# A change to a kernel

A Trainium2 kernel in raw Bass. Each change is traced through the code before it is run; then its result is given, and at the end why.

## The inputs

From the reference program:

~~~python
D_MODEL = 2048
BATCH = 1
SEQ = 256
DEPTH = 1
N_META = 16
Q_BLOCK = 128
HEAD_DIM = 128
FOX_HEADS = 6
FOX_W = FOX_HEADS * HEAD_DIM
DIFF_HEADS = 4
DIFF_QK = 64
DIFF_V = 128
DIFF_W = DIFF_HEADS * DIFF_V
CONV_CH = 768
CONV_WIDTH = 31
MIX_W = FOX_W + DIFF_W + CONV_CH
D_FF = 5632
FFN_CONV = 3
EPS = 1e-6
SUBLN_EPS = 1e-5
FOX_SCALE = HEAD_DIM ** -0.5
DIFF_SCALE = DIFF_QK ** -0.5
O_FQ = 0
O_FK = O_FQ + FOX_W
O_FV = O_FK + FOX_W
O_FF = O_FV + FOX_W
O_DQ = O_FF + FOX_HEADS
O_DK = O_DQ + DIFF_HEADS * 2 * DIFF_QK
O_DV = O_DK + DIFF_HEADS * 2 * DIFF_QK
O_CG = O_DV + DIFF_W
N_IN = O_CG + 2 * CONV_CH
CHUNK = 64
ROPE_THETA = 500000.0
NEG_INF = -1e30
N_BRANCHES = 2
MLA_HEADS = 8
MLA_NOPE = 128
MLA_ROPE = 64
MLA_V = 128
MLA_Q_RANK = 512
MLA_KV_RANK = 256
DSA_HEADS = 8
DSA_KV_HEADS = 2
DSA_GROUP = DSA_HEADS // DSA_KV_HEADS
DSA_HEAD_DIM = 128
DSA_ROT = DSA_HEAD_DIM // 4
IDX_HEADS = 16
IDX_DIM = 64
IDX_ROT = IDX_DIM // 4
DSA_TOPK_MAX = 256
PEER_HEADS = 8
def setup_inputs(seed=0):
    out = dict(first_inputs(seed))
    for name, value in second_inputs(seed + 1).items():
        if name != "x":
            out[name + "_2"] = value
    return out
def setup_inputs(seed=0):
    import zlib
    import numpy as np
    out = dict(_drawn_inputs(seed))
    spreads = {}
    factors = {'ln_b': 3.564,
     'norm_mix_g_2': 5.789,
     'mla_q_norm_g_2': 8.0,
     'mla_kv_norm_g_2': 8.0,
     'norm_ffn_g_2': 26.897,
     'norm_final_g_2': 31.453}
    for name, (base, spread) in spreads.items():
        noise = np.random.default_rng([zlib.crc32(name.encode()), seed]).standard_normal(out[name].shape)
        drawn = base * np.exp(spread * noise) if base else spread * noise
        out[name] = __import__('jax').numpy.asarray(drawn.astype(out[name].dtype))
    for name, factor in factors.items():
        out[name] = (out[name] * factor).astype(out[name].dtype)
    return out
~~~

## The kernel

This version passes the check below. Parts that the changes do not touch are left out, as marked.

~~~python
import math
from contextlib import ExitStack
import numpy as np
import concourse.bass as bass
from concourse import mybir
F32 = mybir.dt.float32
F32R = mybir.dt.float32r
BF16 = mybir.dt.bfloat16
U32 = mybir.dt.uint32
I32 = mybir.dt.int32
ALU = mybir.AluOpType
ACT = mybir.ActivationFunctionType
AX = mybir.AxisListType
D = 2048
KT = 16
# ... lines 16 to 64 left out
def _sides3():
    at = [[] for _ in range(3 * 128 + 8)]
# ... lines 67 to 103 left out
READS = [slot for slot, steps in enumerate(SIDES3) for name, _ in steps if name == "hot_read"]
# ... lines 105 to 108 left out
MAPS = [2 if k == "d" else 1 for k, _ in UNITS]
# ... lines 110 to 117 left out
PLAN = []
# ... lines 119 to 132 left out
PLAN += [("out2", m, c) for m in range(16) for c in range(2)]
PLAN += [("wq", m, c) for m in range(8) for c in range(2)]
PLAN += [("U", j, c) for j in range(JB) for c in range(2)]
for _j in range(JB, 128):
    PLAN += [("U", _j, 0), ("U", _j, 1), ("V", _j - JB, 0)]
PLAN += [("V", j, 0) for j in range(128 - JB, 128)]
PLAN += [("V", j, 1) for j in range(128)]
AT = {key: i for i, key in enumerate(PLAN)}
NCH = len(PLAN)
I1, O1, GU, DN = AT["in1", 0, 0], AT["out1", 0, 0], AT["guk", 0, 0], AT["down", 0, 0]
assert I1 == 0
I2, BA, O2, WQ, U0 = AT["in2k", 0, 0], AT["ba", 0, 0], AT["out2", 0, 0], AT["wq", 0, 0], AT["U", 0, 0]
V1 = AT["V", 0, 1]
PIECE = {AT["V", 10 + 2 * n, 1]: n for n in range(12)}
UEND = [AT["U", j, 1] - U0 for j in range(128)]
UAT = {slot + 1: j for j, slot in enumerate(UEND)}
DONE = [sum(e <= slot + 1 for e in READS) for slot in UEND]
JH = sum(n == 0 for n in DONE)
TILES_DONE = [sum(slot + 1 < e for slot in UEND) for e in READS]
def cols(i):
    name, m, c = PLAN[i]
    if name in ("guk", "in2k"):
        return 128 * ROWS
    if name == "svw":
        return WV * SVW[m][1]
    return FT * 128 - 5 * CH if name == "down" and c == 5 else CH
def shift(i):
    name, m, _ = PLAN[i]
    return 4 * (m % 16) if name in ("in1", "out1") else 4 * (m // 2 % 16) if name == "gu" and m % 2 == 0 else 0
# ... lines 162 to 171 stand in the diff
    at = [[] for _ in range(GU)]
    cost = [1.14] * GU
    def put(slot, name, a, us=0.0):
        at[slot].append((name, a))
        cost[slot] += us
    for m, (kind, h) in enumerate(TILES1):
        cost[read_slot(m)] += 0.36
        if kind == "cg":
            put(read_slot(m) + 1, "gated", h, 0.36)
    for i in range(3):
        put(8 + i, "const", i, 0.5)
    put(read_slot(TILES1.index(("ff", 0))) + 2, "forget", 0, 1.6)
    for u, (kind, h) in enumerate(UNITS):
        b, d = read_slot(VTILE[u]), MAPS[u] - 1
        if not d:
            put(b - 2, "bias", u)
        put(b - 1, "score", u)
        if d:
            put(b, "other", u)
        put(b + d, "max", u, 0.6 * MAPS[u])
        put(b + d, "exp", u)
        put(b + 1 + d, "inv", u, 0.35 if not d else 1.0)
        put(b + 1 + d, "scale", u)
        if d:
            put(b + 3, "blend", u, 0.85)
        put(b + 2, "vturn", u)
        put(b + 3, "vcopy", u)
        put(b + 2 + 2 * d, "turn", u)
        put(b + 3 + 2 * d, "tcopy", u)
# ... lines 201 to 232 left out
def _sidesg():
    at = [[] for _ in range(DN - GU + 8)]
# ... lines 235 to 248 left out
def before(sides, slot, name):
    return sum(n == name for steps in sides[:slot] for n, _ in steps)
# ... lines 251 to 253 left out
def _sides2():
    at = [[] for _ in range(NS2 + 8)]
# ... lines 256 to 333 left out
COPIED = [m for _, m in order2("copy")]
# ... lines 335 to 339 left out
UPS = []
# ... lines 341 to 358 left out
def build(nc, A, out):
    top = ExitStack()
    def new(name):
        return top.enter_context(nc.semaphore(f"s_{name}"))
# ... lines 363 to 367 left out
    ones = alloc(top, "ones", [128, 128])
    iota = alloc(top, "iota", [128, 128])
# ... lines 370 to 379 left out
    ps = [top.enter_context(nc.psum_tensor(f"ps{i}", [128, 512], F32)) for i in range(8)]
# ... lines 381 to 383 left out
    ht = alloc(hscope, "ht", [128, KT, T1])
# ... lines 385 to 405 left out
    hq = [[alloc(mix, f"hq{b}_{i}", [128, T1]) for i in range(3)] for b in range(2)]
# ... lines 407 to 493 left out
    kf = carve(256, "p (q n) -> p q n", q=2)
    sel = carve(384, "p (q n) -> p q n", q=3)
    gsum = carve(8)
    spare = [w[:, i, CH:CH + 128] for w in (wh, wl) for i in range(SN)]
    spare += [x[:, PAD_X[3] + KT * S + 128 * i:PAD_X[3] + KT * S + 128 * i + 128] for x in xbuf for i in range(2)]
    hots = [(a, oh[:, i, :]) for i, a in enumerate(spare)]
    hots += [(par[:, 256 * i:256 * i + 128], par[:, 256 * i + 128:256 * i + 256]) for i in range(NPAR // 256)]
    hots += [(ident[:], par[:, NPAR // 256 * 256:NPAR // 256 * 256 + 128])]
    NHOT = len(hots)
    fin = flatG[:, 0:2 * D].rearrange("p (q d) -> p q d", q=2)
    gain = flatG[:, 2 * D:3 * D]
    squares = flatG[:, 3 * D:5 * D].rearrange("p (q d) -> p q d", q=2)
    ssum = flatG[:, 5 * D:5 * D + 8].rearrange("p (q i) -> p q i", q=2)
    rs_fin = flatG[:, 5 * D + 8:5 * D + 10]
    picked = [tmp[:, n, :] for n in range(3)]
    cmean = tmp[:, 4, 0:TQ]
    def normed_at(half, norm, k, c0, n):
        if norm >= 2:
            o = PAD_X[norm] + S * k + c0
            return xbuf[half][:, o:o + n]
        if half and k >= TAIL:
            o = PAD_E[norm] + XROW * (k - TAIL) + c0
            return x_end[norm][:, o:o + n]
        o = PAD_X[norm] + XROW * (KT * half + k) + c0
        return xw[:, o:o + n]
    def row_at(w, i, r):
        o = 128 * r + shift(i)
        return w[:, i % SN, o:o + 128]
    def part_at(w, i):
        return w[:, i % SN, shift(i):shift(i) + cols(i)]
# ... lines 524 to 531 stand in the diff
    hi, lo, gemm = new("hi"), new("lo"), new("gemm")
    xhi, xlo = new("xhi"), new("xlo")
    ms_sq, ms_add, ms_mm, ms, ms_rt, rs = new("ms_sq"), new("ms_add"), new("ms_mm"), new("ms"), new("ms_rt"), new("rs")
    s_own = {e: new(f"own_{e}") for e in "vsg"}
    s_const = new("const")
    ev1, sig, fgz, fge, negc_ok, cmask_ok, lam_sum, lam_exp, lam_ok = [
        new(n) for n in ("ev1", "sig", "fgz", "fge", "negc", "cmask", "lam_sum", "lam_exp", "lam")]
    cv_acc, cv_mm, cv_mean, cv_dif, cv_sq, cv_var, cv_rt, cv_unit, cv_act, cv_h, cv_l = [
        new(n) for n in ("cv_acc", "cv_mm", "cv_mean", "cv_dif", "cv_sq", "cv_var", "cv_rt", "cv_unit", "cv_act",
                         "cv_h", "cv_l")]
    score, rowmax, expd, inv_ok, vturn, vtok_ok, scaled, normed, turn, pt_a, mixed, y_a, y_v, sub_y, sub_h, sub_l = [
        new(n) for n in ("score", "rowmax", "expd", "inv", "vturn", "vtok", "scaled", "normed", "turn", "pt_a", "mixed", "y_a", "y_v",
                         "sub_y", "sub_h", "sub_l")]
    o_sq, o_ev, o_add, res_v = new("o_sq"), new("o_ev"), new("o_add"), new("res_v")
    ev_gu, gu_t, gu_c, gu_s, gu_m, gu_h, gu_l = [new(n) for n in ("ev_gu", "gu_t", "gu_c", "gu_s", "gu_m", "gu_h", "gu_l")]
    ev2, src, upm, up, rope_p, spread, roped, lat_sq, lat_v, lat_h, lat_l, tab_a, tab, made2, rcol_t, sv_ok = [
        new(n) for n in ("ev2", "src", "upm", "up", "rope_p", "spread", "roped", "lat_sq", "lat_v", "lat_h", "lat_l", "tab_a",
                         "tab", "made2", "rcol_t", "sv")]
    idx_s, idx_r, idx_w, chosen = new("idx_s"), new("idx_r"), new("idx_w"), new("chosen")
    score2, rowmax2, expd2, inv2, normed2, turn2, pt2_ok, mixed2, o_h, o_l, lat_add = [
        new(n) for n in ("score2", "rowmax2", "expd2", "inv2", "normed2", "turn2", "pt2", "mixed2", "o_h", "o_l", "lat_add")]
    gsig, ev_b, mg_z, mg_h, mg_l, res2 = [new(n) for n in ("gsig", "ev_b", "mg_z", "mg_h", "mg_l", "res2")]
    qp_ok, x2_t, x2, sim, sim_a, soft_v, soft_a, place_ok, pick_t, pick = [
        new(n) for n in ("qp", "x2_t", "x2", "sim", "sim_a", "soft_v", "soft_a", "place", "pick_t", "pick")]
    ev_u, gelu, coef, one_a, one_g, one_v, two, hot_mm, g_v, g_a, c_h, c_l = [
        new(n) for n in ("ev_u", "gelu", "coef", "one_a", "one_g", "one_v", "two", "hot_mm", "g_v", "g_a", "c_h", "c_l")]
    v_part, f_add, f_sq, f_ms, f_rt, f_rs, f_out, f_outv = [
        new(n) for n in ("v_part", "f_add", "f_sq", "f_ms", "f_rt", "f_rs", "f_out", "f_outv")]
    block = top.enter_context(nc.Block())
    class Own:
# ... lines 562 to 582 left out
            yield n, src, pexp[0:nq, s, o:o + nk], stat[0:nq, e:e + 1], stat[0:nq, e + 1:e + 2]
    def unit2(u):
        bs, bt = ps[3 + u % 2], ps[5]
        return bs, bt, p2[:, u % 2, :], pt2[:, u % 2, :], st2[:, u % 2, :]
    def source2(x):
        return sqs[WAITING.index(x) % 4]
    def source_free(e, x):
        n = WAITING.index(x) - 4
        if n >= 0:
            e.wait_ge(roped, ROPED.index(("dup", 1) if WAITING[n] == "ki" else WAITING[n]) + 1)
    def rotation(x):
        if isinstance(x, tuple):
            return 0, cst[:, 0, :], snt[:, 0, :], qr[:, x[1], :]
        kind, h = TILES2[x]
        if kind == "iq":
            return 2, cosr[:, 1, :], sinr[:, 1, :], iqs[h % 4]
        return 1, cosr[:, 0, :], sinr[:, 0, :], sk[:, h, :] if kind == "sk" else dq[h]
    def mixed_at(u):
        return ps[3 + u % 2][:, 0:S]
    def relu_at(h, c0=0, n=384):
        return gate[:, 6:12, :].rearrange("p a t -> p (a t)")[:, 384 * (h % 4) + c0:384 * (h % 4) + c0 + n]
    def u_place(j):
        return ps[j % 4][:, 0:S]
    def acc(half, qt, b):
        return ps[4 - 4 * half + 2 * qt + b]
    @block.sync
    def _(y):
        def load(i):
            if i >= RN:
                j = i - RN
# ... lines 613 to 629 stand in the diff
                y.dma_start(posi, A["pos"]).then_inc(d_pos, 16)
                y.dma_start(freq[:, 0:3], A["freq"]).then_inc(d_frq, 16)
            if i == I2 + 5:
                y.wait_ge(rs, RMS.index("post2") + 1)
                y.dma_start(perm[:], A["perm"]).then_inc(d_prm, 16)
                y.dma_start(kmask[:], A["chunk"]).then_inc(d_km, 16)
            if i == WQ + 6:
                y.wait_ge(res2, 16)
                y.dma_start(skt, A["peer_sub_keys_2"]).then_inc(d_skt, 16)
            if i == U0 + 6:
                y.wait_ge(x2, 8)
                y.dma_start(spill, x2t).then_inc(d_spill, 16)
            if i in PIECE:
                n = PIECE[i]
                if n == 0:
                    y.wait_ge(d_spill, 16)
                y.wait_ge(c_l, 128 + 2 * n + 2)
                c = slice(512 * (n % 4), 512 * (n % 4) + 512)
                if n < 8:
                    y.dma_start(fin[:, n // 4, c], spill[:, n // 4, c]).then_inc(d_re, 16)
                else:
                    y.dma_start(gain[:, c], A["g_final"][:, c]).then_inc(d_gf, 16)
            load(i)
        for qt in range(2):
            y.wait_ge(f_out, qt + 1)
            y.dma_start(out[128 * qt:128 * qt + 128, 0:CH], fin[:, qt, 0:CH]).then_inc(d_out[2 * qt], 16)
            y.wait_ge(f_outv, qt + 1)
            y.dma_start(out[128 * qt:128 * qt + 128, CH:2 * CH], fin[:, qt, CH:2 * CH]).then_inc(d_out[2 * qt + 1], 16)
        for n in range(4):
            y.wait_ge(d_out[n], 16)
    @block.tensor
    def _(t):
        def three(o, lh, ll, rh, rl, start, stop):
# ... lines 663 to 668 stand in the diff
            taken(i)
            for k in range(k0, k0 + n):
                if ready:
                    ready(k)
                last = three(o, row_at(wh, i, k - k0), row_at(wl, i, k - k0), *rhs(k), start and k == k0, stop and k == k0 + n - 1)
            last.then_inc(gemm, 1)
        def halves(norm, T, c0=0):
            return lambda k: (normed_at(0, norm, k, c0, T), normed_at(1, norm, k, c0, T))
        def pair(i0, outs, rhs, norm):
            for part in PAIR:
                for i, k in part:
                    n = i0 + i + 2 * (k // 8)
                    if k % 8 == 0:
                        taken(n)
                    if i == 0:
                        t.wait_ge(xlo, 16 * norm + k + 1)
                    last = three(outs[i], row_at(wh, n, k % 8), row_at(wl, n, k % 8), *rhs[i](k), k == 0, k == 15)
                    if k % 8 == 7:
                        last.then_inc(gemm, 1)
        def mean_squares(o, xs):
            for i, x in enumerate(xs):
                last = t.matmul(o, ones[:], x, start=i == 0, stop=i == len(xs) - 1)
            last.then_inc(ms_mm, 1)
        o1 = [ps[m if m < 4 else (m - 4) % 3][:, 0:T1] for m in range(N1)]
        x1 = halves(0, T1)
        def score_1(u, s, slot):
            kind, h = UNITS[u]
            qT, kT, _ = hq[u % 2]
            if s == 0:
                score_free(u, slot)
            elif u:
                t.wait_ge(pt_a, u)
            rows = slice(0, 128) if kind == "f" else slice(64 * s, 64 * s + 64)
            for n, dst, _, _, _ in view1(u, s):
                c, nq, nk, o = BLK[n]
                t.matmul(dst, qT[rows, c:c + nq], kT[rows, 0:nk], start=True, stop=False)
                if kind == "f":
                    t.matmul(dst, gate_q[:, c:c + nq], gate_h[:, h % 2, 0:nk], start=False, stop=False)
                last = t.matmul(dst[:, nk - nq:nk], identb[0:nq, 0:nq], cmask[0:nq, 0:nq], start=False, stop=True)
            last.then_inc(score, 1)
        def score_free(u, slot):
# ... lines 710 to 716 stand in the diff
            if before(SIDES1, slot, "mean"):
                t.wait_ge(cv_mean, 1)
            if u:
                t.wait_ge(expd, 3 * MAP0[u])
            subs = before(SIDES1, slot, "sub_sum")
            if subs:
                t.wait_ge(ms, RMS.index(f"d{subs - 1}") + 1)
        def vturn_1(u):
            t.wait_ge(ev1, VTILE[u] + 1)
            if u:
                if MAPS[u - 1] == 2:
                    t.wait_ge(y_a, u)
                else:
                    t.wait_ge(y_v, u)
            for i, (k0, kn) in enumerate(KTL):
                last = t.transpose(ps[7][0:kn, 128 * i:128 * i + 128], hq[u % 2][2][:, k0:k0 + kn], ident[:])
            last.then_inc(vturn, 1)
        def turn_1(u, slot):
            if MAPS[u] == 2:
                t.wait_ge(normed, u + 1)
            else:
                t.wait_ge(scaled, u + 1)
            if u:
                t.wait_ge(pt_a, u)
            if before(SIDES1, slot, "var"):
                t.wait_ge(cv_var, 1)
            t.transpose(ps[5][0:16, 0:16], pexp[0:16, 0, 0:16], ident[0:16, 0:16])
            t.transpose(ps[5][:, 16:144], pexp[:, 0, 16:144], ident[:])
            t.transpose(ps[5][:, 144:272], pexp[:, 0, 160:288], ident[:])
# ... lines 746 to 750 left out
            t.wait_ge(pt_a, u + 1)
            o = ps[7]
            t.matmul(o[:, 0:272], vtok[:, 0, :], ptr[:, 0, :], start=True, stop=False)
            t.matmul(o[:, 16:272], vtok[:, 1, :], ptr[:, 1, 0:256], start=False, stop=False)
            t.matmul(o[:, 144:272], vtok[0:16, 2, :], ptr[0:16, 2, 0:128], start=False, stop=True).then_inc(mixed, 1)
        def conv_sums(b, src):
            for i in range(CV):
                last = t.matmul(ps[b][:, 0:TQ], ones[:], src[:, i, 0:TQ], start=i == 0, stop=i == CV - 1)
            last.then_inc(cv_mm, 1)
        def side_1(name, a, slot):
            if name == "score":
                score_1(a, 0, slot)
            elif name == "other":
                score_1(a, 1, slot)
            elif name == "vturn":
                vturn_1(a)
            elif name == "turn":
                turn_1(a, slot)
            elif name == "mix":
                mix_1(a)
            elif name == "sub_sum":
                t.wait_ge(y_v, a + 1)
                t.wait_ge(expd, 3 * MAP0[before(SIDES1, slot + 1, "score")])
                mean_squares(ps[3][:, 0:TQ], [tmp[:, 1, 0:TQ]])
            elif name == "mean":
                t.wait_ge(cv_acc, 1)
                t.wait_ge(ms, RMS.index(f"d{DIF - 1}") + 1)
                t.wait_ge(expd, 3 * MAP0[before(SIDES1, slot + 1, "score")])
                conv_sums(3, cacc)
            elif name == "var":
# ... lines 781 to 786 stand in the diff
                t.wait_ge(s_const, 1)
                t.wait_ge(ms_add, 1)
                mean_squares(ps[7][:, 0:T1], [sq1[:, 0, :], sq1[:, 1, :]])
            m, c = slot // 2, slot % 2
            if c == 0 and m >= 4:
                t.wait_ge(ev1, m - 3 if m < 7 else m - 2)
            chunk(slot, o1[m], 8 * c, 8, x1, c == 0, c == 1)
            for name, a in SIDES1[slot]:
                side_1(name, a, slot)
        def mixed_ready(k):
            kind, h = YROWS[k]
            if kind == "f":
                t.wait_ge(y_v, DIF + h + 1)
            elif kind == "d":
                t.wait_ge(sub_l, h + 1)
            else:
                t.wait_ge(cv_l, h + 1)
        for slot in range(O1, GU):
            _, m, c = PLAN[slot]
            if c == 0:
                if m < 3:
                    t.wait_ge(ev1, N1 - 2 + m)
                elif m == 3:
                    t.wait_ge(expd, 3 * (MAP0[-1] + MAPS[-1]))
                    t.wait_ge(cv_mean, 1)
                elif m == 5:
                    t.wait_ge(pt_a, NU)
                elif m >= FIRST:
                    t.wait_ge(o_ev, m - FIRST + 1)
            chunk(slot, ps[m % FIRST][:, 0:TQ], 8 * c, 8, lambda k: (yh[:, k, :], yl[:, k, :]), c == 0, c == 1,
                  mixed_ready if m == 0 else None)
            for name, a in SIDES1[slot]:
                side_1(name, a, slot)
# ... lines 820 to 825 stand in the diff
            for k in range(KT):
                taken(i0 + k)
                t.wait_ge(xlo, 16 * norm + k + 1)
                for n in range(ROWS):
                    last = three(outs[n], row_at(wh, i0 + k, n), row_at(wl, i0 + k, n), *rhs[n % 2](k), k == 0, k == KT - 1)
                last.then_inc(gemm, 1)
                if k == KT - 2:
                    t.wait_ge(ms_add, norm + 1)
                    mean_squares(ps[7][:, 0:T], [rows[:, 0, 0:T], rows[:, 1, 0:T]])
        xg = [halves(1, TQ), halves(1, S, HALO)]
        t.wait_ge(o_ev, 16)
        by_rows(GU, [og(n) for n in range(ROWS)], xg, 1, mt, TQ)
        for n in range(ROWS, 2 * FT):
            if n == 7:
                t.wait_ge(ms, RMS.index("x2") + 1)
            else:
                t.wait_ge(ev_gu, READG.index(n - 8) + 1)
            for c in range(2):
                chunk(AT["gu", n, c], og(n), 8 * c, 8, xg[n % 2], c == 0, c == 1)
        for m in range(16):
            if m < 4:
                t.wait_ge(ev_gu, READG.index(2 * FT - 8 + m) + 1)
            else:
                t.wait_ge(o_ev, 16 + m - 3)
            for c in range(6):
                chunk(DN + 6 * m + c, ps[m % 4][:, 0:S], 8 * c, 8 if c < 5 else 4, lambda k: (ah[:, k, :], al[:, k, :]),
                      c == 0, c == 5, (lambda k: t.wait_ge(gu_l, k + 1)) if m == 0 else None)
# ... lines 853 to 858 stand in the diff
            if kind == "up":
                t.wait_ge(up, a + 1)
            elif kind == "sv":
                t.wait_ge(sv_ok, a + 1)
            else:
                t.wait_ge(ev2, READ2.index(key) + 1)
        def free2(key):
            if key == ("in2", 0):
                t.wait_ge(ms, RMS.index("x3") + 1)
            elif HELD2[key]:
                read_out(HELD2[key])
        def free7(x):
            n = SPREAD.index(x)
            if n == 0:
                read_out(("in2", 0))
            else:
                t.wait_ge(spread, n)
        def rope_2(x):
            if isinstance(x, tuple):
                t.wait_ge(up, 8 + x[1] + 1)
            else:
                t.wait_ge(src, COPIED.index(x) + 1)
            if x == 0:
                t.wait_ge(d_prm, 16)
            free7(x)
            t.matmul(ps[7][:, 0:S], perm[:, rotation(x)[0], :], source2(x), start=True, stop=True).then_inc(rope_p, 1)
        def dup_2(i):
            t.wait_ge(ev2, READ2.index(("row", 6)) + 1)
            free7((("dup", i), 0))
            for part in range(2):
# ... lines 889 to 935 left out
        def turn_2(u):
            _, bt, pw, _, _ = unit2(u)
# ... lines 938 to 973 left out
        def up_chunk(i):
            name, c, _ = PLAN[i]
# ... lines 976 to 979 left out
            for n in tiles:
                _, _, j, per = UPS[n]
# ... lines 982 to 1050 left out
        def by_token(m):
# ... lines 1052 to 1054 left out
            for i in range(4):
                last = t.transpose(ps[4 + m % 3][:, 128 * i:128 * i + 128],
                                   ht[:, k0 + i, NM + 128 * qt:NM + 128 * qt + 128], ident[:])
# ... lines 1058 to 1144 left out
    def _(v):
        own = Own("v")
        def cut(i):
# ... lines 1148 to 1153 left out
        def low_row(norm, k, c0, T, gain_name):
            v.wait_ge(xhi, 16 * norm + k + 1)
            v.scalar_tensor_tensor(normed_at(1, norm, k, 0, T), ht[:, k, c0:c0 + T], pc(gain_name, k),
# ... lines 1157 to 1175 left out
        def post_row(k, mt_, T, c0):
            v.tensor_tensor(mt_[:, k, 0:T], mt_[:, k, 0:T], tmp[:, 4, 0:T], ALU.mult).then_inc(own.up(), 1)
            v.wait_ge(own.sem, own.n)
            v.tensor_tensor(ht[:, k, c0:c0 + T], ht[:, k, c0:c0 + T], mt_[:, k, 0:T], ALU.add).then_inc(res_v, 1)
        for what, k in RAMP1:
            if what == "x":
                if k == 0:
                    v.wait_ge(d_par0, 16)
                low_row(0, k, 0, T1, "g_pre_mix")
            else:
                cut(I1 + k)
# ... lines 1187 to 1189 left out
        def constants(i):
            if i == 0:
                v.wait_ge(d_cm, 16)
                v.tensor_copy(cmask[:], cmask32[:]).then_inc(cmask_ok, 1)
                v.wait_ge(d_par, 16)
# ... lines 1195 to 1228 left out
        def forget():
# ... lines 1230 to 1235 left out
            v.wait_ge(s_const, 5)
            v.tensor_tensor_scan(gate_q[0:6, :], ones[0:6, 0:1].to_broadcast([6, T1]), z, 0.0, ALU.mult,
# ... lines 1238 to 1289 left out
        def taps(items):
            if items[0] == (0, 0):
                v.wait_ge(d_par, 16)
                v.wait_ge(s_const, 3)
# ... lines 1294 to 1353 left out
        for slot in range(4, GU):
            if slot < 8:
                cut(slot + 2)
# ... lines 1357 to 1363 left out
            if slot >= 8:
                cut(slot + 2)
        inverse_root("post1", ps[7][:, 0:TQ], D, EPS, tmp[:, 4, 0:TQ])
        def ramp(i0, norm, mt_, T, c0, gain_name, name, dst):
# ... lines 1368 to 1373 left out
            for k in range(KT):
                cut(i0 + k + 2)
# ... lines 1376 to 1412 left out
        for slot in range(KT, DN - GU):
            for name, f in SIDESG[slot]:
                side_g(name, f)
            cut(GU + slot + 2)
# ... lines 1417 to 1443 left out
        for i in range(DN, I2):
# ... lines 1445 to 1448 left out
            cut(i + 2)
# ... lines 1450 to 1456 left out
        def cos_2(x):
            kind, c, _, dst = rotation(x)
# ... lines 1459 to 1473 left out
        def sin_2(x):
            _, _, s_, dst = rotation(x)
# ... lines 1476 to 1595 left out
        for slot in range(KT, len(SIDES2)):
            for name, a in SIDES2[slot]:
                side_2(name, a)
            if slot < NS2:
                cut(I2 + slot + 2)
        for n in range(32):
            m, i = n // 2, n % 2
            cut(BA + n + 2)
# ... lines 1604 to 1612 left out
        for m in range(16):
            cut(O2 + 2 * m + 2)
            cut(O2 + 2 * m + 3)
            whole(O2 + 2 * m + 1)
            v.tensor_tensor(ht[:, m, NM:T1], ht[:, m, NM:T1], ps[m % 4][:, 0:S], ALU.add).then_inc(res2, 1)
# ... lines 1618 to 1622 left out
        for slot in range(16):
            cut(WQ + slot + 2)
# ... lines 1625 to 1675 left out
                v.tensor_copy(f16[:, q, :, :], x16[:, q, :, :]).then_inc(own.up(), 1)
            for h in (2 * i, 2 * i + 1):
                va = v16[:, q, 2 * h, :].unsqueeze(2).to_broadcast([128, 16, 16])
                vb = v16[:, q, 2 * h + 1, :].unsqueeze(1).to_broadcast([128, 16, 16])
                v.tensor_tensor(cand[:, h, :].rearrange("p (a b) -> p a b", a=16), va, vb, ALU.add).then_inc(own.up(), 1)
            top16_begin(("cand", q, i), rows)
        def soft_3(q, part):
            gw = sel[:, 2, :].rearrange("p (h s) -> p h s", h=8)
            if part == 0:
                if q:
                    v.wait_ge(pick_t, 1)
                after(own.n)
                v.tensor_tensor(gw, tv[:, q, :, :], tv[:, q, :, 0:1].to_broadcast([128, 8, 16]),
                                ALU.subtract).then_inc(soft_v, 1)
                return
            v.wait_ge(soft_a, q + 1)
            v.tensor_reduce(gsum, gw, AX.X, ALU.add).then_inc(own.up(), 1)
            after(own.n)
            v.reciprocal(gsum, gsum).then_inc(own.up(), 1)
            after(own.n)
            v.tensor_tensor(gw, gw, gsum.unsqueeze(2).to_broadcast([128, 8, 16]), ALU.mult).then_inc(own.up(), 1)
        def place_3(q, i, part):
            xs = f16[:, q, :, :].rearrange("p (h two) k -> p h two k", two=2)[:, :, i, :]
            after(own.n)
            if part == 0:
                if i == 0:
                    pv = tp[:, q, :, :].rearrange("p h s -> p (h s)")
                    v.tensor_scalar(tpi[:, 0, :], pv, 4, None, ALU.logical_shift_right).then_inc(own.up(), 1)
                    v.tensor_scalar(tpi[:, 1, :], pv, 15, None, ALU.bitwise_and).then_inc(own.up(), 1)
# ... lines 1705 to 1711 stand in the diff
            elif part == 1:
                for h in range(8):
                    ev = eq[:, 16 * h:16 * h + 16, :]
                    v.tensor_tensor(ev, ev, xs[:, h, :].unsqueeze(1).to_broadcast([128, 16, 16]),
                                    ALU.mult).then_inc(own.up(), 1)
            else:
                v.tensor_reduce(sel[:, i, :], eq, AX.X, ALU.add).then_inc(place_ok, 1)
                v.wait_ge(place_ok, 2 * q + i + 1)
        def hot_3(n):
            if n == 0:
                v.wait_ge(pick, 2)
            for tk in range(4 * n, 4 * n + 4):
                if tk >= NHOT:
                    v.wait_ge(hot_mm, tk - NHOT + 1)
                v.tensor_scalar(hots[tk % NHOT][1], iota[:], picked[1][:, tk:tk + 1], picked[2][:, tk:tk + 1], ALU.is_equal,
                                ALU.mult).then_inc(two, 1)
                if WHO[tk % 8] == "D":
                    v.tensor_scalar(hots[tk % NHOT][0], iota[:], picked[0][:, tk:tk + 1], None,
                                    ALU.is_equal).then_inc(one_v, 1)
        def hot_read(n):
            k = TILES_DONE[n]
            v.wait_ge(gelu, k)
            v.wait_ge(hot_mm, 4 * n + 4)
            pv = ps[5 + n % 3][:].rearrange("p (t i) -> p i t", t=4)
            v.tensor_tensor(G[:, 0:k, 4 * n:4 * n + 4], G[:, 0:k, 4 * n:4 * n + 4], pv[:, 0:k, :], ALU.mult).then_inc(g_v, 1)
        def side_3(name, a):
            if name == "top":
                top_3(*a)
            elif name == "cand":
# ... lines 1741 to 1766 left out
        for i in range(U0, V1):
# ... lines 1768 to 1776 left out
            cut(i + 2)
# ... lines 1778 to 1781 left out
        for j in range(128):
            if j < 127:
                coef_low(128 + j + 1)
            cut(V1 + j + 2)
# ... lines 1786 to 1801 left out
            r = rs_fin[:, qt:qt + 1]
            y = fin[:, qt, CH:2 * CH]
            v.wait_ge(f_sq, 4 + 2 * qt + 2)
            v.tensor_reduce(r, ssum[:, qt, :], AX.X, ALU.add).then_inc(own.up(), 1)
            v.wait_ge(own.sem, own.n)
            v.tensor_scalar(r, r, 1.0 / D, EPS, ALU.mult, ALU.add).then_inc(f_ms, 1)
            v.wait_ge(f_rt, qt + 1)
            v.reciprocal(r, r).then_inc(f_rs, 1)
            v.wait_ge(f_rs, qt + 1)
            v.scalar_tensor_tensor(y, y, r, gain[:, CH:2 * CH], ALU.mult, ALU.mult).then_inc(f_outv, 1)
    @block.scalar
    def _(s):
        own = Own("s")
        def cut(i):
            if i >= NCH:
                return
            s.wait_ge(d_w[i % RN], 16 * (i // RN + 1))
            if i >= SN:
                s.wait_ge(gemm, i - SN + 1)
            s.copy(part_at(wh, i), raw[:, i % RN, 0:cols(i)]).then_inc(hi, 1)
        def whole(i):
            s.wait_ge(gemm, i + 1)
        def high_row(norm, k, c0, T, gain_name):
            s.activation(normed_at(0, norm, k, 0, T), ht[:, k, c0:c0 + T], ACT.Copy, scale=pc(gain_name, k)).then_inc(xhi, 1)
        def squares_of(sq_, c0, T, i):
            s.activation(sq_[:, 4 * i:4 * i + 4, 0:T], ht[:, 4 * i:4 * i + 4, c0:c0 + T], ACT.Square).then_inc(ms_sq, 1)
        def root(name, dst):
            s.wait_ge(ms, RMS.index(name) + 1)
            s.activation(dst, dst, ACT.Sqrt).then_inc(ms_rt, 1)
        def load_root_table(n):
# ... lines 1832 to 1839 stand in the diff
            else:
                cut(I1 + k)
        for i in range(4):
            squares_of(sq1, 0, T1, i)
        def read_1(m):
            kind, h = TILES1[m]
            if kind == "cg":
                g_ = tmp[:, 2 + h % 2, :]
                s.wait_ge(ev1, m + 1)
                s.activation(g_, g_, ACT.Sigmoid).then_inc(sig, 1)
            elif kind == "ff":
                z, e = tmp[0:6, 4, :], tmp[0:6, 5, :]
                s.wait_ge(fgz, 1)
                s.activation(e, z, ACT.Abs).then_inc(own.up(), 1)
                s.wait_ge(own.sem, own.n)
                s.activation(e, e, ACT.Exp, scale=-1.0).then_inc(own.up(), 1)
                s.wait_ge(own.sem, own.n)
                s.activation(e, e, ACT.Ln, bias=1.0).then_inc(fge, 1)
        def exp_1(u):
            if u:
                s.wait_ge(turn, u)
            s.wait_ge(rowmax, 3 * (MAP0[u] + MAPS[u]))
            for sm in range(MAPS[u]):
                for n, src, w, most, total in view1(u, sm):
                    s.activation(w, src, ACT.Exp, bias=most, accum_out=total).then_inc(expd, 1)
        def vcopy_1(u):
            s.wait_ge(vturn, u + 1)
            if u:
                s.wait_ge(mixed, u)
            s.copy(vtok[:, 0:2, :], ps[7][:, 0:256].rearrange("p (a b) -> p a b", a=2))
# ... lines 1870 to 1876 left out
        def tcopy_1(u):
# ... lines 1878 to 1880 left out
            else:
                s.wait_ge(s_const, 6)
# ... lines 1883 to 1945 left out
        for slot in range(4, GU):
            if slot == GU - 1:
                load_root_table(0)
            cut(slot + 2)
# ... lines 1950 to 1963 left out
        def ramp(i0, norm, mt_, T, c0, gain_name, name, dst):
            cut(i0 + 2)
            for k in range(-3, KT):
                if k >= 0:
                    cut(i0 + k + 3)
# ... lines 1969 to 1989 left out
        for slot in range(KT, DN - GU):
            cut(GU + slot + 3)
            for name, f in SIDESG[slot]:
                side_g(name, f)
        for m in range(16):
            for c in range(6):
                if m == 15 and c == 5:
                    load_root_table(1)
                if DN + 6 * m + c + 3 < I2 + 2:
                    cut(DN + 6 * m + c + 3)
# ... lines 2000 to 2011 left out
        def side_2(name, a):
# ... lines 2013 to 2041 left out
            elif name == "exp":
                bs, _, pw, _, st = unit2(a)
# ... lines 2044 to 2049 left out
            elif name == "scale":
                _, _, pw, _, st = unit2(a)
# ... lines 2052 to 2055 left out
            elif name == "tcopy":
                _, bt, _, pT, _ = unit2(a)
# ... lines 2058 to 2064 left out
        def read_up(i):
            name, c, _ = PLAN[i]
# ... lines 2067 to 2083 left out
        for slot in range(KT, len(SIDES2)):
            if KT < slot < NS2:
                cut(I2 + slot + 2)
# ... lines 2087 to 2090 left out
        for n in range(32):
            m, i = n // 2, n % 2
            cut(BA + n + 2)
# ... lines 2094 to 2099 left out
        for m in range(16):
            cut(O2 + 2 * m + 2)
            cut(O2 + 2 * m + 3)
# ... lines 2103 to 2108 left out
        for slot in range(16):
            cut(WQ + slot + 2)
# ... lines 2111 to 2116 left out
        def side_3(name, a):
# ... lines 2118 to 2131 left out
            elif name == "hot":
                for tk in range(4 * a, 4 * a + 4):
                    if WHO[tk % 8] == "A":
# ... lines 2135 to 2137 left out
                        s.activation(one, iota[:], ACT.Abs, bias=picked[0][:, tk:tk + 1], scale=-1.0).then_inc(own.up(), 1)
                        s.wait_ge(own.sem, own.n)
                        s.activation(one, one, ACT.Relu, bias=ones[:, 0:1], scale=-1.0).then_inc(one_a, 1)
# ... lines 2141 to 2162 left out
        for i in range(U0, V1):
            slot = i - U0
            cut(i + 2)
# ... lines 2166 to 2169 left out
            if PLAN[i + 1][0] == "V":
                coef_high(PLAN[i + 1][1] + 128 * PLAN[i + 1][2])
        def square_up(half, qt, b):
            i, n = 2 * half + b, 4 * half + 2 * qt + b
            s.wait_ge(f_add, n + 1)
            s.activation(squares[:, qt, 512 * i:512 * i + 512], fin[:, qt, 512 * i:512 * i + 512], ACT.Square,
                         accum_out=ssum[:, qt, i:i + 1]).then_inc(f_sq, 1)
        for j in range(128):
            if j < 127:
                coef_high(128 + j + 1)
            cut(AT["V", j, 1] + 2)
            if j in (50, 52, 54, 56):
                square_up(0, (j - 50) // 4, (j - 50) // 2 % 2)
        for qt in range(2):
            load_root_table(2 + qt)
            square_up(1, qt, 0)
            square_up(1, qt, 1)
            r, x = rs_fin[:, qt:qt + 1], fin[:, qt, 0:CH]
            s.wait_ge(f_ms, qt + 1)
            s.activation(r, r, ACT.Sqrt).then_inc(f_rt, 1)
            s.wait_ge(f_rs, qt + 1)
            s.activation(x, x, ACT.Copy, scale=r).then_inc(f_out, 1)
    @block.gpsimd
    def _(g):
        own = Own("g")
        def add_squares(T, base):
            for m in range(1, 15):
                g.wait_ge(o_sq, base + m + 1)
                if m > 1:
# ... lines 2199 to 2205 stand in the diff
        g.memset(gate_k[:], 0.0).then_inc(own.up(), 1)
        g.wait_ge(own.sem, own.n)
        g.memset(gate_q[32:38, :], 1.0).then_inc(s_const, 1)
        g.memset(gate_k[0:6, :], 1.0).then_inc(s_const, 1)
        g.wait_ge(s_const, 5)
        g.memset(ptr[:], 0.0).then_inc(s_const, 1)
        add_squares(TQ, 0)
        add_squares(S, 16)
        g.wait_ge(pick, 2)
        for tk in range(S):
            if WHO[tk % 8] == "P":
                if tk >= NHOT:
                    g.wait_ge(hot_mm, tk - NHOT + 1)
                g.tensor_scalar(hots[tk % NHOT][0], iota[:], picked[0][:, tk:tk + 1], None, ALU.is_equal).then_inc(one_g, 1)
    px.close()
    top.close()
def tiles(w, order=None):
    k, m = w.shape
    return np.ascontiguousarray(w.reshape(k // 128, 128, m // 128, 128).transpose(2, 1, 0, 3)).reshape(m // 128, 128, k)
def feature(v):
    return np.asarray(v).reshape(-1, 128).T
def layouts(I):
    f = {k: np.asarray(v) for k, v in I.items()}
    A = {}
    h = np.concatenate([f["meta_tokens"], f["x"][0]], axis=0)
    A["hT"] = np.ascontiguousarray(h.T.reshape(KT, 128, T1).transpose(1, 0, 2))
    parts = {n: feature(f[n][0] if f[n].ndim > 1 else f[n]) for n, w in PARAMS
             if n not in ("w_dw", "w_ffn_conv", "b_f", "lam")}
    parts["w_dw"] = f["w_dw"][0].T.reshape(CV, 128, 31).transpose(1, 0, 2).reshape(128, -1)
    parts["w_ffn_conv"] = f["w_ffn_conv"][0].T.reshape(FT, 128, 3).transpose(1, 0, 2).reshape(128, -1)
# ... lines 2236 to 2240 left out
    A["par"] = np.ascontiguousarray(np.concatenate([parts[n] for n, _ in PARAMS], axis=1))
# ... lines 2242 to 2252 left out
        A[n] = tiles(f[n][0])
# ... lines 2254 to 2289 left out
    A["iota"] = np.ascontiguousarray(np.broadcast_to(np.arange(128, dtype=np.float32), (128, 128)))
# ... lines 2291 to 2328 left out
~~~

## The check

Each version is built for the chip and then run in the instruction-level simulator with its race detector on. The run must end, and the outputs must be finite and agree with the reference within bounds. A version can fail by a data race, a semaphore race, a deadlock, NaN or inf, wrong values, a read of memory that it has not written, or a refusal by the build. The simulator fills memory that was never written with NaN and refuses most reads of bytes that still belong to an earlier tile.

## Change 1, to the kernel above

~~~diff
--- before.py
+++ after.py
@@ -162,10 +162,12 @@
 def ends(i):
     name, m, c = PLAN[i]
     return m if c == 1 else None
+HROWS = [0, 2, 4, 8, 12]
 RAMP = [("x", k) for k in range(10)] + [("cut", 2)] + [("x", k) for k in range(10, 14)] + [("cut", 3)]
 RAMP += [("x", 14), ("x", 15), ("cut", 4), ("cut", 5)]
-RAMP1 = RAMP[0:4] + [("cut", 0), ("cut", 1)] + RAMP[4:]
-PAIR = [[(i, k) for k in range(8) for i in range(2)], [(0, k) for k in range(8, 16)], [(1, k) for k in range(8, 16)]]
+RAMP1 = RAMP[0:2] + [("cut", 0)] + RAMP[2:4] + [("cut", 1)] + RAMP[4:]
+PAIR = [[(i, k) for i in range(2) for k in range(4)] + [(i, k) for k in range(4, 8) for i in range(2)],
+        [(0, k) for k in range(8, 16)], [(1, k) for k in range(8, 16)]]
 def read_slot(m):
     return 7 if m < 2 else 8 if m < 4 else 2 * m + 2
 def _sides1():
@@ -524,8 +526,8 @@
     def pc(name, i=0):
         return par[:, PCOL[name] + i:PCOL[name] + i + 1]
     d_w = [new(f"d_w{i}") for i in range(RN)]
-    d_par0, d_par, d_ident, d_iota, d_cm = new("d_par0"), new("d_par"), new("d_ident"), new("d_iota"), new("d_cm")
-    d_h = [new(f"d_h{g}") for g in range(4)]
+    d_par0, d_par, d_ident, d_cm = new("d_par0"), new("d_par"), new("d_ident"), new("d_cm")
+    d_h = [new(f"d_h{g}") for g in range(len(HROWS))]
     d_km, d_pos, d_frq, d_prm, d_skt = new("d_km"), new("d_pos"), new("d_frq"), new("d_prm"), new("d_skt")
     d_spill, d_re, d_gf = new("d_spill"), new("d_re"), new("d_gf")
     d_out = [new(f"d_o{i}") for i in range(4)]
@@ -613,17 +615,18 @@
                 y.wait_ge(lo, j + 1)
             y.dma_start(raw[:, i % RN, 0:cols(i)], chunk_ap(i)).then_inc(d_w[i % RN], 16)
         y.dma_start(par[:, 0:16], A["par"][:, 0:16]).then_inc(d_par0, 16)
-        y.dma_start(ht[:, 0:4, :], A["hT"][:, 0:4, :]).then_inc(d_h[0], 16)
+        y.dma_start(ht[:, 0:2, :], A["hT"][:, 0:2, :]).then_inc(d_h[0], 16)
         load(0)
+        y.dma_start(ht[:, 2:4, :], A["hT"][:, 2:4, :]).then_inc(d_h[1], 16)
         load(1)
-        y.dma_start(ht[:, 4:8, :], A["hT"][:, 4:8, :]).then_inc(d_h[1], 16)
+        y.dma_start(ht[:, 4:8, :], A["hT"][:, 4:8, :]).then_inc(d_h[2], 16)
         load(2)
-        y.dma_start(ht[:, 8:12, :], A["hT"][:, 8:12, :]).then_inc(d_h[2], 16)
-        y.dma_start(ht[:, 12:16, :], A["hT"][:, 12:16, :]).then_inc(d_h[3], 16)
+        y.dma_start(ht[:, 8:12, :], A["hT"][:, 8:12, :]).then_inc(d_h[3], 16)
+        y.dma_start(ht[:, 12:16, :], A["hT"][:, 12:16, :]).then_inc(d_h[4], 16)
         load(3)
         y.dma_start(par[:, 16:], A["par"][:, 16:]).then_inc(d_par, 16)
         y.dma_start(ident[:], A["ident"]).then_inc(d_ident, 16)
-        y.dma_start(iota[:], A["iota"]).then_inc(d_iota, 16)
+        y.dma_start(iota[:], A["iota"]).then_inc(d_ident, 16)
         y.dma_start(cmask32[:], A["causal"]).then_inc(d_cm, 16)
         for i in range(RN, NCH):
             if i == GU + 40:
@@ -663,6 +666,9 @@
             t.matmul(o, lh, rh, start=start, stop=False)
             t.matmul(o, lh, rl, start=False, stop=False)
             return t.matmul(o, ll, rh, start=False, stop=stop)
+        def keep_busy(o, n):
+            for _ in range(n):
+                t.matmul(o, ones[:], ones[:], start=True, stop=True)
         def taken(i):
             t.wait_ge(lo, i + 1)
         def chunk(i, o, k0, n, rhs, start, stop, ready=None):
@@ -710,7 +716,7 @@
             t.wait_ge(ev1, VTILE[u])
             t.wait_ge(cmask_ok, 1)
             if u == 0:
-                t.wait_ge(d_ident, 16)
+                t.wait_ge(d_ident, 32)
                 t.wait_ge(s_const, 2)
             if u >= DIF:
                 t.wait_ge(fge, u - DIF + 2)
@@ -781,6 +787,8 @@
                 t.wait_ge(cv_sq, CV)
                 t.wait_ge(pt_a, before(SIDES1, slot + 1, "turn"))
                 conv_sums(6, ua)
+        t.wait_ge(s_const, 1)
+        keep_busy(ps[7][:, 0:128], 22)
         pair(I1, o1[0:2], [x1, x1], 0)
         for slot in range(4, O1):
             if slot == 6:
@@ -820,6 +828,7 @@
         t.wait_ge(o_sq, 16)
         t.wait_ge(o_add, 14)
         mean_squares(ps[7][:, 0:TQ], [tmp[:, 0, 0:TQ], tmp[:, 5, 0:TQ]])
+        keep_busy(ps[6][:, 0:128], 22)
         def og(n):
             return ps[n % 8][:, 0:TQ if n % 2 == 0 else S]
         def by_rows(i0, outs, rhs, norm, rows, T):
@@ -853,6 +862,7 @@
         t.wait_ge(o_sq, 32)
         t.wait_ge(o_add, 28)
         mean_squares(ps[7][:, 0:S], [tmp[:, 0, 0:S], tmp[:, 5, 0:S]])
+        keep_busy(ps[6][:, 0:128], 22)
         x3 = halves(2, S)
         def read_out(key):
             kind, a = key
@@ -1705,7 +1715,7 @@
                     for n in range(2):
                         after(own.n - 1)
                         v.tensor_copy(kf[:, n, :], tpi[:, n, :]).then_inc(own.up(), 1)
-                    v.wait_ge(d_iota, 16)
+                    v.wait_ge(d_ident, 32)
                     after(own.n)
                 v.tensor_tensor(eq, kf[:, i, :].unsqueeze(2).to_broadcast([128, 128, 16]),
                                 iota[:, 0:16].unsqueeze(1).to_broadcast([128, 128, 16]), ALU.is_equal).then_inc(own.up(), 1)
@@ -1832,8 +1842,8 @@
             s.activation(col[:, n:n + 1], ones[:, 0:1], ACT.Sqrt)
         for what, k in RAMP1:
             if what == "x":
-                if k % 4 == 0:
-                    s.wait_ge(d_h[k // 4], 16)
+                if k in HROWS:
+                    s.wait_ge(d_h[HROWS.index(k)], 16)
                 if k == 0:
                     s.wait_ge(d_par0, 16)
                 high_row(0, k, 0, T1, "g_pre_mix")
@@ -2199,7 +2209,7 @@
                     g.wait_ge(o_add, base // 16 * 14 + m - 1)
                 g.tensor_tensor(tmp[:, 0, 0:T], tmp[:, 0, 0:T], tmp[:, 1 + (m - 1) % 4, 0:T], ALU.add).then_inc(o_add, 1)
         g.memset(ones[:], 1.0).then_inc(s_const, 1)
-        g.wait_ge(d_ident, 16)
+        g.wait_ge(d_ident, 32)
         g.tensor_copy(identb[:], ident[:]).then_inc(s_const, 1)
         g.memset(ua[:, :, 0:30], 0.0).then_inc(s_const, 1)
         g.memset(gate_q[:], 0.0).then_inc(own.up(), 1)
~~~

### Trace

1. The hunks in order.
 - `HROWS = [0, 2, 4, 8, 12]` is new; `RAMP1` moves `("cut", 0)` to after x1, so that `("cut", 1)` stands directly after x3; the first part of `PAIR` is reordered.
 - `d_iota` goes away; `d_h` has five semaphores instead of four.
 - On sync, `ht` rows 0:4 become 0:2 and 2:4, with load(0) between them and load(1) after; `iota` now increments `d_ident`.
 - `keep_busy(o, n)` is new on TensorE.
 - `score_free` waits for `d_ident` 32.
 - Before `pair`: a wait on `s_const` 1 and 22 matmuls into `ps[7][:, 0:128]`.
 - After the post1 mean of squares: 22 matmuls into `ps[6][:, 0:128]`.
 - After the post-FFN mean of squares: the same again.
 - `place_3` waits for `d_ident` 32; scalar's ramp waits by `HROWS`; gpsimd waits for `d_ident` 32.

2. `PAIR`, by hand. The first part is now (0,0)…(0,3), (1,0)…(1,3), (0,4), (1,4), … (0,7), (1,7). Its entries still number 16, each once. `taken(n)` fires at k = 0: n = 0, then n = 1 after four k steps. `last.then_inc(gemm, 1)` fires at k = 7: (0,7) gives chunk 0, (1,7) gives chunk 1, so `gemm` still counts chunks in plan order. Parts two and three are unchanged (chunks 2 and 3).
 Does i = 1 read an x row that was not awaited? Only i = 0 waits, `t.wait_ge(xlo, 16 * norm + k + 1)`. For k 0–3 the i = 0 entries stand earlier and waited up to `xlo` 4; from k = 4 on each (0,k) precedes (1,k). Closed.
 The two accumulation groups are `o1[0]` and `o1[1]`, that is `ps[0]` and `ps[1]`: separate banks, so one group's start cannot clear the other's bits.

3. `RAMP1` against deadlock. The order is x0 x1 cut0 x2 x3 cut1 x4…x9 cut2 x10…x13 cut3 x14 x15 cut4 cut5. Scalar and vector walk the same list, so `hi`, `xhi`, `lo`, `xlo` count as before. TensorE needs lo 1, then xlo 1–4, then lo 2, xlo 5–8, lo 3.
 Could a cut wait for TensorE while TensorE waits for the ramp? Scalar's cut(i) waits `gemm` i − SN + 1 once i >= SN. For cut4 or cut5 that is at most a count of early chunks. Chunk 0 needs only x0–x7 and cuts 0 and 1, and these all precede cut2. Relative to the old list only cuts 0 and 1 move, and both stay before x4; cut0 now comes earlier and cut1 stays directly after x3. No new cycle arises.

4. `HROWS` on scalar. `if k in HROWS: s.wait_ge(d_h[HROWS.index(k)], 16)`: k = 0 waits index 0 (rows 0:2), k = 2 index 1 (2:4), k = 4 index 2 (4:8), k = 8 index 3 (8:12), k = 12 index 4 (12:16). Each semaphore has one DMA of 16. The row ranges tile 0:16 without gap or overlap. Vector reads `ht` after `v.wait_ge(xhi, 16 * norm + k + 1)`, which follows scalar's wait. `squares_of` runs after the whole ramp on scalar. Closed. The semaphore total is unchanged: one lost, one gained.

5. `d_ident` shared by two DMAs. The Trainium skill's DMA page warns that two DMAs in flight on one semaphore can satisfy an intermediate count with mixed increments. Here `ident` and `iota` add 16 each, and 32 is the final total, so 32 can be met only when both have landed. The printed waits are `score_free` (32), gpsimd (32) and `place_3` (32); no printed wait stays at 16, and none on `d_iota` is printed.
 Can the wait for iota stall something iota depends on? Both DMAs are issued after load(3) and before `for i in range(RN, NCH)`. The unconditional loads 0–3 are below RN if the ring has at least four slots, which the loop's start from RN after load(3) implies. The issue therefore never depends on gpsimd. Closed.
 Other iota readers: vector's, scalar's and gpsimd's one-hots follow the picks, which follow `place_3` on vector. gpsimd waits `pick` 2 and has also waited for 32 itself.

6. First `keep_busy`, bank 7. The operands are `ones[:]`, F32 [128, 128], and the output is 128 fp32 columns, within a bank. Who writes `ones`? `g.memset(ones[:], 1.0).then_inc(s_const, 1)` is gpsimd's first instruction, before its `d_ident` wait, so `t.wait_ge(s_const, 1)` covers it. The next increment needs `d_ident` 32 and comes after the memset on that engine. No engine has touched `ps[7]` yet; the next writer is TensorE's own `mean_squares(ps[7][:, 0:T1], …)` at slot 6, which starts afresh with `start=i == 0`. The Trainium skill's PSUM page says matmuls complete in program order. Nobody reads the junk. Closed.

7. Second `keep_busy`, bank 6, after `t.wait_ge(o_sq, 16)` and `t.wait_ge(o_add, 14)`. Notably `t.wait_ge(o_ev, 16)` stands later, before `by_rows`. Could an engine still be reading bank 6?
 Earlier users include "var", which puts `conv_sums(6, ua)` there, and its wait on `pt_a` suggests turns share the bank. `mixed_ready` at out1 tile 0 waits `cv_l` for every conv row and `y_v` or `sub_l` for the others, which lie downstream of `cv_var` and of the mix. m == 5 also waits `pt_a` NU. These readers are finished.
 Out1 tiles use `ps[m % FIRST]`, and FIRST is left out. With FIRST 6, bank 6 has no out1 tile at all. With FIRST 7, tiles 6 and 13 lie there. Tile 15's start then proves only `o_ev` 9, so tile 13's eviction has to follow from `o_sq` 16. The lines that raise `o_sq` and `o_ev` are left out. Where the square is taken from the evicted copy, `o_sq` 16 implies the eviction; where one in-order engine does both, tile 15's square comes after tile 13's eviction. A separate engine evicting independently of the squares would leave a gap, but two engines reading one bank unordered would itself be a collision. This stays the residual risk, with no printed line showing a fault.
 The vector read of `ps[7]` by `inverse_root("post1", …)` runs beside these matmuls, but in another bank. `by_rows` later writes bank 6 with a fresh start on the same engine.

8. Third `keep_busy`, bank 6. Down tiles use `ps[m % 4]`, banks 0–3, so the late o_ev reads do not touch bank 6. The last gu tile there is n = 86 (FT = 44, 88 tiles, 86 % 8 = 6). Down's first tile waits `gu_l` k + 1 for all 44 rows, and row 43 is the product built from tiles 86 and 87, so tile 86 has been read. Vector's later root is of `ps[7]`. Closed.

9. Side effects. `ones` is still intact, as `mean_squares` uses it immediately before each later burst. The 22 matmuls raise no semaphore, so no count moves, and each overwrites with `start=True, stop=True`; these repeated matmul writes on TensorE need no wait.

10. Weighing. Reordering, split loads, the merged semaphore and two of the bursts close on printed lines. The riskiest access is the burst into `ps[6]` after out1, ahead of the `o_ev` 16 wait; `t.wait_ge(o_sq, 16)` together with `mixed_ready`'s waits closes it unless FIRST is 7 and the eviction is independent of the squares. A pass is the forecast, with a data race as the alternative.

Verdict before the run: it passes the check (chance of passing: 84 in 100).

### Result

The version passed the check. It also gave the right result on a Trainium2 chip.

## Why change 1 passed

A near version failed with a semaphore race:

~~~text
SemaphoreRace: Activation (I-36677) waits for semaphore $109 s_d_h0 >= 16, which can be met by SP (I-53) (incremented it to 16) and also by SP (I-55) (incremented it to 32): on hardware the wait may pass after either.
~~~

From that version to this one:

~~~diff
--- before.py
+++ after.py
@@ -163,4 +163,5 @@
     name, m, c = PLAN[i]
     return m if c == 1 else None
+HROWS = [0, 2, 4, 8, 12]
 RAMP = [("x", k) for k in range(10)] + [("cut", 2)] + [("x", k) for k in range(10, 14)] + [("cut", 3)]
 RAMP += [("x", 14), ("x", 15), ("cut", 4), ("cut", 5)]
@@ -526,6 +527,6 @@
         return par[:, PCOL[name] + i:PCOL[name] + i + 1]
     d_w = [new(f"d_w{i}") for i in range(RN)]
-    d_par0, d_par, d_ident, d_iota, d_cm = new("d_par0"), new("d_par"), new("d_ident"), new("d_iota"), new("d_cm")
-    d_h = [new(f"d_h{g}") for g in range(4)]
+    d_par0, d_par, d_ident, d_cm = new("d_par0"), new("d_par"), new("d_ident"), new("d_cm")
+    d_h = [new(f"d_h{g}") for g in range(len(HROWS))]
     d_km, d_pos, d_frq, d_prm, d_skt = new("d_km"), new("d_pos"), new("d_frq"), new("d_prm"), new("d_skt")
     d_spill, d_re, d_gf = new("d_spill"), new("d_re"), new("d_gf")
@@ -617,14 +618,14 @@
         y.dma_start(ht[:, 0:2, :], A["hT"][:, 0:2, :]).then_inc(d_h[0], 16)
         load(0)
-        y.dma_start(ht[:, 2:4, :], A["hT"][:, 2:4, :]).then_inc(d_h[0], 16)
+        y.dma_start(ht[:, 2:4, :], A["hT"][:, 2:4, :]).then_inc(d_h[1], 16)
         load(1)
-        y.dma_start(ht[:, 4:8, :], A["hT"][:, 4:8, :]).then_inc(d_h[1], 16)
+        y.dma_start(ht[:, 4:8, :], A["hT"][:, 4:8, :]).then_inc(d_h[2], 16)
         load(2)
-        y.dma_start(ht[:, 8:12, :], A["hT"][:, 8:12, :]).then_inc(d_h[2], 16)
-        y.dma_start(ht[:, 12:16, :], A["hT"][:, 12:16, :]).then_inc(d_h[3], 16)
+        y.dma_start(ht[:, 8:12, :], A["hT"][:, 8:12, :]).then_inc(d_h[3], 16)
+        y.dma_start(ht[:, 12:16, :], A["hT"][:, 12:16, :]).then_inc(d_h[4], 16)
         load(3)
         y.dma_start(par[:, 16:], A["par"][:, 16:]).then_inc(d_par, 16)
         y.dma_start(ident[:], A["ident"]).then_inc(d_ident, 16)
-        y.dma_start(iota[:], A["iota"]).then_inc(d_iota, 16)
+        y.dma_start(iota[:], A["iota"]).then_inc(d_ident, 16)
         y.dma_start(cmask32[:], A["causal"]).then_inc(d_cm, 16)
         for i in range(RN, NCH):
@@ -716,5 +717,5 @@
             t.wait_ge(cmask_ok, 1)
             if u == 0:
-                t.wait_ge(d_ident, 16)
+                t.wait_ge(d_ident, 32)
                 t.wait_ge(s_const, 2)
             if u >= DIF:
@@ -1715,5 +1716,5 @@
                         after(own.n - 1)
                         v.tensor_copy(kf[:, n, :], tpi[:, n, :]).then_inc(own.up(), 1)
-                    v.wait_ge(d_iota, 16)
+                    v.wait_ge(d_ident, 32)
                     after(own.n)
                 v.tensor_tensor(eq, kf[:, i, :].unsqueeze(2).to_broadcast([128, 128, 16]),
@@ -1842,8 +1843,6 @@
         for what, k in RAMP1:
             if what == "x":
-                if k % 4 == 0 and k:
-                    s.wait_ge(d_h[k // 4], 16)
-                elif k in (0, 2):
-                    s.wait_ge(d_h[0], 16 if k == 0 else 32)
+                if k in HROWS:
+                    s.wait_ge(d_h[HROWS.index(k)], 16)
                 if k == 0:
                     s.wait_ge(d_par0, 16)
@@ -2211,5 +2210,5 @@
                 g.tensor_tensor(tmp[:, 0, 0:T], tmp[:, 0, 0:T], tmp[:, 1 + (m - 1) % 4, 0:T], ALU.add).then_inc(o_add, 1)
         g.memset(ones[:], 1.0).then_inc(s_const, 1)
-        g.wait_ge(d_ident, 16)
+        g.wait_ge(d_ident, 32)
         g.tensor_copy(identb[:], ident[:]).then_inc(s_const, 1)
         g.memset(ua[:, :, 0:30], 0.0).then_inc(s_const, 1)
~~~

The place most easily broken is the split load of `ht`. Rows 0:2 and 2:4 are two DMAs that can be in flight together. In the near version both raised `d_h[0]`, and scalar waited for 16 before row 0 and 32 before row 2. The message names that wait: `s_d_h0 >= 16` can be met by SP (I-53) at 16 and also by SP (I-55), which takes the semaphore to 32. The Trainium skill's DMA page gives the hardware reason: completion is counted per SDMA engine, so a later DMA's early increments can fill the count while the first has not landed, and it asks for one semaphore per in-flight slot.

The passing version has five semaphores, `range(len(HROWS))`, one DMA of 16 on each, and `s.wait_ge(d_h[HROWS.index(k)], 16)` at k = 0, 2, 4, 8, 12. Every wait is for a full total.

`ident` and `iota` do share `d_ident`, yet every printed wait on it is for 32, the sum of both, so no printed wait is for an intermediate value. In the near version `iota` had its own `d_iota`, and `d_ident` was waited at 16 with a single DMA behind it.

The rule comes from the message and the skill page.

The trace in hindsight. Steps 4 and 5 decided it: one DMA of 16 per `d_h` semaphore, and `d_ident` waited only at 32. Recounted: the five row ranges cover 0:16, and the first part of `PAIR` has 16 entries.

One detail of step 3 is false: in the old `RAMP1`, `("cut", 0)` stood between x3 and `("cut", 1)`, so `("cut", 1)` did not "stay" directly after x3, and only `("cut", 0)` changed its place relative to the other entries. The step's conclusion that no new cycle arises does not depend on it.

Step 5 cites the shared-semaphore warning that matches the near version's failure, though it applies it to `d_ident`; step 4 notes the single DMA behind each `d_h`. Step 7 rested on left-out lines, FIRST and the instructions that raise `o_sq` and `o_ev`; the pass shows the simulator found no conflict at bank 6. Step 6's "No engine has touched `ps[7]` yet" rests on the printed order. The chip result is a single reported right result.

To carry over. When one load is split into several DMAs, check that each wait on their semaphore asks for the full total of every DMA that may be in flight on it; a wait for a part of the total needs a semaphore of its own, unless each increment it does not count is ordered after the wait or after the increments it counts.
